# A change to a kernel

A Trainium2 kernel in Tile. Each change is traced through the code before it is run; then its result is given, and at the end why.

## The inputs

From the reference program:

~~~python
D_MODEL = 1024
BATCH = 1
SEQ = 256
DEPTH = 2
N_A = DEPTH // 2
N_B = DEPTH - N_A
CONV_WIDTH = 31
N_HEADS = 8
HEAD_DIM = 64
V_DIM = 2 * HEAD_DIM
QK_WIDTH = 2 * N_HEADS * HEAD_DIM
V_WIDTH = N_HEADS * V_DIM
N_BUCKETS = 32
MAX_DISTANCE = 128
Q_BLOCK = 128
N_EXPERTS = 16
N_GROUPS = 4
EXPERTS_PER_GROUP = N_EXPERTS // N_GROUPS
TOP_K = 2
D_EXPERT = 512
ALPHA = (2.0 * DEPTH) ** 0.25
BETA = (8.0 * DEPTH) ** -0.25
LN_EPS = 1e-5
DEPTH_2 = 1
N_META = 16
SSD_HEAD_DIM = 64
SSD_INNER = D_MODEL
SSD_HEADS = SSD_INNER // SSD_HEAD_DIM
SSD_GROUPS = 2
SSD_STATE = 128
SSD_CONV = 4
CHUNK = 128
SB_HEAD_DIM = 64
SB_WIDTH = D_MODEL
SB_HEADS = SB_WIDTH // SB_HEAD_DIM
MIX_WIDTH = SSD_INNER + SB_WIDTH
D_FF = 256 * ((8 * D_MODEL // 3 + 255) // 256)
FFN_CONV = 3
EPS = 1e-6
XBC_WIDTH = SSD_INNER + 2 * SSD_GROUPS * SSD_STATE
OFF_Z = 0
OFF_XBC = OFF_Z + SSD_INNER
OFF_DT = OFF_XBC + XBC_WIDTH
OFF_Q = OFF_DT + SSD_HEADS
OFF_K = OFF_Q + SB_WIDTH
OFF_V = OFF_K + SB_WIDTH
def setup_inputs(seed=0):
    out = dict(first_inputs(seed))
    for name, value in second_inputs(seed + 1).items():
        if name != "x":
            out[name + "_2"] = value
    return out
def setup_inputs(seed=0):
    import zlib
    import numpy as np
    out = dict(_drawn_inputs(seed))
    spreads = {}
    factors = {'b_subln_g': 2.852, 'ssd_conv_b_2': 6.832, 'ffn_conv_b_2': 8.0}
    for name, (base, spread) in spreads.items():
        noise = np.random.default_rng([zlib.crc32(name.encode()), seed]).standard_normal(out[name].shape)
        drawn = base * np.exp(spread * noise) if base else spread * noise
        out[name] = __import__('jax').numpy.asarray(drawn.astype(out[name].dtype))
    for name, factor in factors.items():
        out[name] = (out[name] * factor).astype(out[name].dtype)
    return out
~~~

## The kernel

This version passes the check below. Parts that the changes do not touch are left out, as marked.

~~~python
import math
from contextlib import ExitStack
import ml_dtypes
import numpy as np
import concourse.bass as bass
import concourse.tile as tile
from concourse import mybir
F32 = mybir.dt.float32
FR = mybir.dt.float32r
BF16 = mybir.dt.bfloat16
I32 = mybir.dt.int32
AF = mybir.ActivationFunctionType
ALU = mybir.AluOpType
AX = mybir.AxisListType
P = 128
D = 1024
KT = D // P
T = 256
TB = T // P
# ... lines 20 to 24 left out
NE = 16
NG = 4
EG = 4
DE = 512
# ... lines 29 to 47 left out
TAPS = 4
# ... lines 49 to 55 left out
NM = L - M0
# ... lines 57 to 63 left out
COL_AT = {}
# ... lines 65 to 69 left out
ROWS = [("b_pw2", D), ("mix_g0", D), ("mix_b0", D), ("ffn_g0", D), ("ffn_b0", D), ("mix_g1", D), ("mix_b1", D),
        ("ffn_post", D), ("router_b", NE), ("dt_bias", 16), ("a_log", 16), ("lam", 256)]
ROW_AT = {}
# ... lines 73 to 77 left out
def shape_constants():
# ... lines 79 to 82 left out
    return {
        "m": {"ident": np.eye(P), "iota": np.broadcast_to(1 + np.arange(CAP), (P, CAP)), "tie": np.broadcast_to(tie.reshape(1, 16), (P, 16))},
        "mb": {"before": i[:, None] < i[None, :], "ones_b": np.ones((P, P))},
        "e": {"tri": i[:, None] <= i[None, :], "mean": np.full((P, P), 1.0 / D), "ntri": -(i[:, None] >= i[None, :]).astype(np.float32),
# ... lines 87 to 105 left out
CST, CST_AT = {}, {}
# ... lines 107 to 115 left out
def pack(I):
# ... lines 117 to 120 left out
    a["xT"] = x.T.reshape(KT, P, T).transpose(1, 0, 2)
# ... lines 122 to 145 left out
    c["router_w"] = g["router_w"].reshape(KT, P, NE).transpose(1, 0, 2).reshape(P, -1)
    c["groups"] = (np.arange(P)[:, None] % 32 == np.arange(NE)[None, :]).astype(np.float32)
# ... lines 148 to 175 left out
    for l in range(DEPTH):
        us = []
        for p in range(NE // 2):
            for nm in ("moe_w_gate", "moe_w_up", "moe_w_down"):
                ua = [units_q(g[nm][l][2 * p + s]) for s in range(2)]
                for h in range(2):
                    for c in (slice(0, 1024), slice(1024, 2048)):
# ... lines 183 to 185 left out
    a["wk"] = units_p(g["w_kv"][:, :D], order)
    a["wq"] = units_p(g["b_w_q"][0], order)
    a["wv"] = np.concatenate([units_q(g["w_kv"][:, D + 512 * h:D + 512 * (h + 1)]) for h in range(2)])
# ... lines 189 to 195 left out
    a["wout"] = np.concatenate([units_p(wo2[D:], range(KT)), units_p(wo2[:D], range(KT))])
# ... lines 197 to 199 left out
class Net:
    LAG = LAGS[0]
    def __init__(self, tc, I, out, dbg=None):
        self.tc = tc
        self.nc = tc.nc
        self.I = I
# ... lines 206 to 209 left out
        self.live = []
# ... lines 211 to 215 left out
        self.held = {}
# ... lines 217 to 222 left out
        self.held[name] = pool.tile(list(src.shape), BF16 if name[-1] == "b" else F32, name=name)
        dma(self.held[name], src)
    def col(self, name, j=0, n=1):
        g, at = COL_AT[name]
        return self.held[f"cols_{g}"][:, at + j:at + j + n]
    def cst(self, name):
        g, at, n = CST_AT[name]
        return self.held[f"cst_{g}"][:, at:at + n]
    def row(self, name, pool, tag, late=False):
        at, n = ROW_AT[name]
        t = pool.tile([P, n], F32, tag=tag, name=f"row_{name}")
        src = self.I["rows"]
        (self.load if late else self.nc.scalar.dma_start)(t, bass.AP(tensor=src.tensor, offset=src.offset + at, ap=[[0, P], [1, n]]))
# ... lines 236 to 238 left out
    def bank(self, name):
        return self.ps.tile([P, 512], F32, tag="ps", name=name)
    def pool(self, ctx, name, bufs, side="right", **k):
        return ctx.enter_context(self.tc.tile_pool(name=name, bufs=bufs, side=side, reuse_waits="tile", **k))
    def order(self, phases):
        plan = []
        add = lambda nm, *ix: plan.extend((nm, i) for i in ix)
# ... lines 246 to 253 left out
        if "D" in phases:
# ... lines 255 to 267 left out
        t = self.rings[ring].tile([P, 2, 1024], F32, tag="unit", name=f"u_{nm}_{i}")
# ... lines 269 to 295 left out
    def after(self, ins, prev):
        self.tc.add_manual_dep(ins.ins, prev.ins.name, mybir.DependencyInfo(mybir.DependencyClass.NoSync, mybir.DependencyReason.DATA), reason="order")
        return ins
    def expect(self, label, prev, engines=(mybir.EngineType.PE,)):
# ... lines 300 to 302 left out
        self.tc.add_manual_dep(hint, prev.ins.name, mybir.DependencyInfo(mybir.DependencyClass.NoSync, mybir.DependencyReason.DATA), reason="order")
# ... lines 304 to 307 left out
    def warm(self, n):
        pw = self.bank("warm")
        for _ in range(n):
            m = self.nc.tensor.matmul(pw, self.warm_b, self.warm_b[:, 0:1].to_broadcast([P, 512]), start=True, stop=True)
            self.tc.keep_in_program_order(m)
    def split_half(self, w, s, lo=None, pin=None):
        nc = self.nc
        w = w[s]
        h = self.wsp.tile([P, 1024], FR, tag="wh", name="wh")
        l = self.wsp.tile([P, 1024], FR, tag="wl", name="wl")
        c = nc.scalar.activation(h, w, AF.Copy)
        if pin:
            self.after(c, pin)
        self.n_half += 1
        eng = lo or (nc.gpsimd if self.n_half % 2 else nc.vector)
        if lo == "both":
            for eng, c in ((nc.vector, slice(0, 512)), (nc.gpsimd, slice(512, 1024))):
                eng.tensor_tensor(l[:, c], w[:, c], h[:, c].bitcast(F32), ALU.subtract)
        else:
            eng.tensor_tensor(l, w, h.bitcast(F32), ALU.subtract)
# ... lines 328 to 330 left out
        mm(ps, lh, rh, start=first, stop=False)
        mm(ps, lh, rl, start=False, stop=False)
        mm(ps, ll, rh, start=False, stop=last)
# ... lines 334 to 368 left out
    def normalize(self, src, dst, name, table=None):
        nc = self.nc
        mv = self.tiny.tile([P, TB, 2], F32, tag="bnmv", name=f"mv_{name}")
        for tb in range(TB):
# ... lines 373 to 383 left out
        for tb in range(TB):
            c = slice(tb, tb + 1)
            nc.vector.tensor_scalar(dst[tb][:, :512], src[tb][0], mv[:, tb, 0:1], r[:, c], op0=ALU.subtract, op1=ALU.mult)
# ... lines 387 to 389 left out
    def to_fm(self, src, evac, name):
        nc = self.nc
        for i in range(KT // 2):
            bank = self.bank(f"fm_{name}{i}").rearrange("p (j t) -> p j t", j=2)
            for tb in range(TB):
                for j in range(2):
                    nc.tensor.transpose(bank[:, j, tb * P:(tb + 1) * P], src[tb][:, (2 * i + j) * P:(2 * i + j + 1) * P], self.ident)
# ... lines 397 to 401 left out
    def build(self, phases="ABCDE"):
        tc, nc = self.tc, self.nc
        self.order(phases)
        with ExitStack() as ctx:
# ... lines 406 to 416 left out
            self.yy = self.pool(cy, "yy", 1)
# ... lines 418 to 443 left out
            if "D" in phases:
# ... lines 445 to 459 left out
    def inject(self, name):
        xs = [self.act.tile([P, D], F32, tag=f"xacc{tb}", name=f"inj_{name}{tb}") for tb in range(TB)]
        for tb in range(TB):
# ... lines 463 to 467 left out
    def first_loads(self, between=lambda: None):
        nc = self.nc
        if self.plan and self.plan[0][0] == "pw1":
            for q in range(4):
                nc.sync.dma_start(self.xT[:, 2 * q:2 * q + 2], self.I["xT"][:, 2 * q:2 * q + 2])
# ... lines 473 to 477 left out
        self.ident = self.cst("ident")
        self.rbias = self.row("router_b", self.const, "router_b")
    def rel_bias(self, pool):
# ... lines 481 to 490 left out
        nc.scalar.dma_start(self.vecd, vec.unsqueeze(1).to_broadcast([NH, P, 384]))
    def open_a(self, late, early):
# ... lines 493 to 498 left out
        self.xT = self.pe1.tile([P, KT, T], F32, tag="big0", name="xT")
    def phase_a(self, late, early, c3):
        nc = self.nc
        a, a2, e1, e2, e4 = self.pl, self.pl2, self.pe1, self.pe2, self.pe4
        xT = self.xT
        PADW = CW - 1
        xh = a.tile([P, KT, T], FR, tag="ah", name="xh")
        xl = a.tile([P, KT, T], FR, tag="al", name="xl")
# ... lines 507 to 512 left out
        for q in range(4):
            s = slice(2 * q, 2 * q + 2)
            if q in XH_ACT:
                nc.scalar.activation(xh[:, s], xT[:, s], AF.Copy)
            else:
                nc.vector.tensor_copy(xh[:, s], xT[:, s])
            nc.vector.tensor_tensor(xl[:, s], xT[:, s], xh[:, s].bitcast(F32), ALU.subtract)
# ... lines 520 to 525 left out
        AT = [0] + [CONV_SHARED + i * CW for i in range(NPE - 1)]
        hph = e1.tile([P, NPE, PADW + T], FR, name="hph")
        hpl = e1.tile([P, NPE, PADW + T], FR, name="hpl")
        NW = AT[-1] + CW
        wch = e1.tile([P, NW], FR, name="wch")
        wcl = e1.tile([P, NW], F32, name="wcl")
        for at, j, n in ((0, CONV_PE[0], CONV_SHARED), (CONV_SHARED, CONV_PE[1], NW - CONV_SHARED)):
            taps = self.col("w_dw", j * CW, n)
            nc.gpsimd.tensor_copy(wch[:, at:at + n], taps)
            nc.gpsimd.tensor_tensor(wcl[:, at:at + n], taps, wch[:, at:at + n].bitcast(F32), ALU.subtract)
        def diags():
            n = 0
            for i in range(NPE):
                for k in range(0, taps_of(i), TAPS):
                    t = e4.tile([P, 2, TAPS, P], FR, tag="dg", name=f"dg{i}_{k}")
                    at, m = AT[i] + k, min(TAPS, taps_of(i) - k)
                    for s, w in enumerate((wch.bitcast(F32), wcl)):
                        if n < DIAGS or n % 2:
                            for q in range(m):
                                d = nc.scalar.activation(t[:, s, q], self.ident, AF.Copy, scale=w[:, at + q:at + q + 1])
                                if n == 0 and s == 0 and q == 0:
                                    self.tc.keep_in_program_order(d)
                        else:
                            nc.gpsimd.tensor_tensor(t[:, s, :m], self.ident.unsqueeze(1).to_broadcast([P, m, P]),
                                                    w[:, at:at + m].unsqueeze(2).to_broadcast([P, m, P]), ALU.mult)
                    n += 1
                    yield t
        def split_h(j):
            i = CONV_PE.index(j)
            nc.scalar.activation(hph[:, i], hp[:, j], AF.Copy)
            nc.gpsimd.tensor_tensor(hpl[:, i], hp[:, j], hph[:, i].bitcast(F32), ALU.subtract)
# ... lines 557 to 566 left out
        res = [self.act.tile([P, D], F32, tag=f"xacc{tb}", name=f"res{tb}") for tb in range(TB)]
        n = [self.act.tile([P, D], F32, tag=f"x{tb}", name=f"n{tb}") for tb in range(TB)]
        for j in range(KT):
# ... lines 570 to 581 left out
            sg = e2.tile([P, T], F32, tag="sg", name=f"sg{j}")
            nc.scalar.activation(sg, pb[:, 0], AF.Sigmoid, bias=self.col("b_pw1", KT + j))
            nc.vector.scalar_tensor_tensor(hp[:, j, PADW:], pb[:, 1], self.col("b_pw1", j), sg, op0=ALU.add, op1=ALU.mult)
# ... lines 585 to 587 left out
        bp2 = self.row("b_pw2", self.yy, "yl", late=True)
        for tb in range(TB):
            self.load(res[tb], self.I["x"][tb * P:(tb + 1) * P])
        for i, j in enumerate(CONV_PE):
            pc = self.bank(f"cv{j}")[:, :T]
            n_taps = taps_of(i)
            for c in range(0, n_taps, TAPS):
                t = dg.pop(0) if dg else next(dgs)
                for k in range(c, min(c + TAPS, n_taps)):
                    s = slice(k, k + T)
# ... lines 598 to 605 left out
        for tb in range(TB):
            halves.append([self.bank(f"ty{tb}{h}") for h in range(2)])
            for j in range(KT):
                nc.tensor.transpose(halves[tb][j // 4][:, j % 4 * P:(j % 4 + 1) * P], y[:, j, tb * P:(tb + 1) * P], self.ident)
        self.warm(W["a"])
        self.normalize(halves, n, "a", AF.Silu)
# ... lines 612 to 614 left out
        sh = a.tile([P, KT, T], FR, tag="ah", name="sh")
        sl = a.tile([P, KT, T], FR, tag="al", name="sl")
        def evac(j, pt):
            s = a2.tile([P, T], F32, tag="sil", name=f"sil{j}")
            nc.scalar.activation(s, pt, AF.Silu, bias=self.col("a_b", j), scale=self.col("a_g", j))
            nc.vector.tensor_copy(sh[:, j], s)
            nc.vector.tensor_tensor(sl[:, j], s, sh[:, j].bitcast(F32), ALU.subtract)
        self.to_fm(n, evac, "s")
        for tb in range(TB):
# ... lines 624 to 633 left out
    def proj_q(self, nm, units, ah, al, done, pp=None, lo=None):
        pp = pp or [[self.bank(f"{nm}_{tb}{nh}") for nh in range(2)] for tb in range(TB)]
        k0 = 0
        for u in units:
            w = self.unit(nm, u)
            hl = {}
            steps = [(kk, tb, nh) for kk in range(2) for tb in range(TB) for nh in range(2)]
            if u == KT // 2 - 1:
                steps.sort(key=lambda x: x[1:])
            for kk, tb, nh in steps:
# ... lines 644 to 648 left out
                s = slice(nh * 512, nh * 512 + 512)
                t = slice(tb * P, tb * P + P)
# ... lines 651 to 654 left out
    def mix_rows(self, l, late=True):
        return [self.row(f"mix_{c}{l}", self.yy, t, late) for c, t in (("g", "yh"), ("b", "yl"))]
    def moe(self, l, n, gname, bname, last_rings, rows):
        nc = self.nc
        with ExitStack() as ctx:
            b1 = self.pool(ctx, f"mb1_{l}", 1)
            b2 = self.pool(ctx, f"mb2_{l}", 2)
            self.LAG = LAGS[1]
            self.retire = {r: f"moe{l}" for r in last_rings}
            xacc = n
            xnh, xnl = [], []
            for tb in range(TB):
                xnh.append(self.act.tile([P, D], FR, tag=f"x{tb}", name=f"nh_{l}{tb}"))
                xnl.append(b1.tile([P, D], FR, tag=f"nl{tb}", name=f"nl_{l}{tb}"))
                nc.scalar.activation(xnh[tb], n[tb], AF.Copy)
            g_row, b_row = rows
            x1T = b1.tile([P, KT, T], F32, tag="xe", name=f"x1T{l}")
            def evac(j, pt):
                d = x1T[:, j]
                if j // 2 % 2 == 0:
                    nc.vector.tensor_scalar(d, pt, self.col(gname, j), self.col(bname, j), op0=ALU.mult, op1=ALU.add)
                else:
                    nc.scalar.activation(d, pt, AF.Identity, bias=self.col(bname, j), scale=self.col(gname, j))
            self.to_fm(n, evac, f"x1T{l}")
            lg = self.bank(f"lg{l}")
            for k in range(KT):
                r = slice(32 * (k % 4), 32 * (k % 4) + 32)
                nc.tensor.matmul(lg[r, :T], self.col("router_w", NE * k, 32), x1T[:, k], start=k < 4, stop=k >= 4)
            lgs = b1.tile([P, T], F32, tag="h", name=f"lgs{l}")
            nc.scalar.activation(lgs, lg[:, :T], AF.Copy)
            pa = self.bank(f"aff{l}")
            for tb in range(TB):
                nc.tensor.matmul(pa[:, tb * NE:(tb + 1) * NE], lgs[:, tb * P:(tb + 1) * P], self.col("groups", 0, NE), start=True, stop=True)
            aff = b1.tile([P, TB, NE], F32, name=f"affs{l}")
            nc.scalar.activation(aff, pa[:, :TB * NE].rearrange("p (t e) -> p t e", t=TB), AF.Sigmoid)
# ... lines 690 to 696 stand in the diff
                for tb in range(TB):
# ... lines 698 to 706 stand in the diff
                        c = slice(j * P, (j + 1) * P)
                        for tb in range(TB):
                            sel = st[:, tb].rearrange("p e s -> p (e s)")
                            i0 = nc.tensor.matmul(px[:, k], xnh[tb][:, c], sel, start=tb == 0, stop=False)
                            if g:
                                self.after(i0, self.upped)
                            nc.tensor.matmul(px[:, k], xnl[tb][:, c], sel, start=False, stop=tb == TB - 1)
                        if k:
# ... lines 715 to 733 stand in the diff
                self.upped = nc.tensor.matmul(ps[64:128], b, rb, start=first, stop=last)
            def both(i, k):
                return [w.rearrange("p (k n) -> p k n", k=k) for w in self.unit(f"moe{l}", i)]
            def up(p, q, xe, name):
                ps = self.bank(f"{name}{l}{p}")
                for h in range(2):
                    for s in range(2):
                        wa, wb = both(12 * p + 4 * q + 2 * h + s, 2)
                        for kk in range(2):
                            k = 4 * h + 2 * s + kk
                            o = P * (p % 2)
                            col2(ps, xe[:, k, o:o + 64], xe[:, k, o + 64:o + 128], wa[:, kk], wb[:, kk], k == 0, k == KT - 1)
                return ps
            def combine(yh, yl, sT, p, last=None, tbs=range(TB)):
                pin = (lambda ins: self.after(ins, self.upped)) if last and p < 7 or tbs == [0] else lambda ins: None
                for tb in tbs:
                    for nh in range(2):
                        pc = last[tb][nh] if last else self.bank(f"pc{l}{p}{tb}{nh}")
                        s = slice(nh * 512, nh * 512 + 512)
                        pin(nc.tensor.matmul(pc, sT[:, tb], yh[:, s], start=not last, stop=False))
                        pin(nc.tensor.matmul(pc, sT[:, tb], yl[:, s], start=False, stop=not last or p == 7))
# ... lines 755 to 762 stand in the diff
                self.after(nc.vector.scalar_tensor_tensor(xacc[tb], n[tb], ALPHA, g_row, op0=ALU.mult, op1=ALU.mult), self.taken)
                nc.vector.scalar_tensor_tensor(xacc[tb], b_row, ALPHA, xacc[tb], op0=ALU.mult, op1=ALU.add)
            prev = sums = None
            def split(tb, high, low, eng):
                xh, xl = [self.act.tile([P, D], FR, tag=t, name=f"x{c}_{l}{tb}") for c, t in (("h", high), ("l", low))]
                nc.scalar.activation(xh, xacc[tb], AF.Copy)
                eng.tensor_tensor(xl, xacc[tb], xh.bitcast(F32), ALU.subtract)
                return xh, xl
            def residual(tb, xh, xl):
                for nh in range(2):
                    s = slice(nh * 512, (nh + 1) * 512)
                    nc.tensor.matmul(sums[tb][nh], identr, xh[:, s], start=True, stop=False)
                    nc.tensor.matmul(sums[tb][nh], identr, xl[:, s], start=False, stop=False)
            for p in range(8):
                if p == 7:
                    parts = split(0, "x0", "x1", nc.gpsimd)
                pg = up(p, 0, xe, "pg")
                if p == 7:
                    sums = [[self.bank(f"sum{l}{tb}{nh}") for nh in range(2)] for tb in range(TB)]
                    residual(0, *parts)
# ... lines 783 to 806 stand in the diff
                for k in range(4):
                    nc.tensor.transpose(pt[:, k], h[:, k * P:(k + 1) * P], self.ident)
# ... lines 809 to 816 stand in the diff
                    for kk in range(2):
                        wa, wb = both(12 * p + 8 + 2 * hh + kk, 1)
                        k = 2 * hh + kk
                        for nh in range(2):
                            s = slice(nh * 512, nh * 512 + 512)
                            col2(py[nh], hT[:, k, 0:64], hT[:, k, 64:128], wa[:, 0, s], wb[:, 0, s], k == 0, k == 3)
                yh = self.yy.tile([P, D], FR, tag="yh", name=f"yh{l}{p}")
                yl = self.yy.tile([P, D], FR, tag="yl", name=f"yl{l}{p}")
                for nh in range(2):
                    s = slice(nh * 512, nh * 512 + 512)
                    nc.scalar.activation(yh[:, s], py[nh], AF.Copy, scale=gc)
                    nc.vector.scalar_tensor_tensor(yl[:, s], py[nh], gc, yh[:, s].bitcast(F32), op0=ALU.mult, op1=ALU.subtract)
                prev = (yh, yl, sT, p)
            combine(*prev, sums)
            if f"y{2 * l + 1}0" in self.dbg:
                for tb in range(TB):
                    t = self.act.tile([P, D], F32, tag=f"xacc{tb}", name=f"d_{l}{tb}")
                    for nh in range(2):
                        nc.vector.tensor_copy(t[:, nh * 512:(nh + 1) * 512], sums[tb][nh])
                    self.dump(f"y{2 * l + 1}{tb}", t)
        self.LAG = LAGS[0]
        return [self.act.tile([P, D], F32, tag=f"xacc{tb}", name=f"y_{l}{tb}") for tb in range(TB)], sums
    def rank(self, pool, v, n, name):
        nc = self.nc
        g = v.shape[1]
        vi = v.unsqueeze(2).to_broadcast([P, g, n, n])
        vj = v.unsqueeze(3).to_broadcast([P, g, n, n])
        tie = self.cst("tie").rearrange("p (j i) -> p j i", j=4)[:, :n, :n].unsqueeze(1).to_broadcast([P, g, n, n])
        d = pool.tile([P, g, n, n], F32, tag="h", name=f"rkd_{name}")
        nc.vector.tensor_tensor(d, vi, vj, ALU.subtract)
        nc.vector.tensor_tensor(d, d, tie, ALU.is_ge)
        rk = pool.tile([P, g, n], F32, tag=f"rk{g}", name=f"rk_{name}")
        nc.vector.tensor_reduce(rk, d, AX.X, ALU.add)
        return rk
    def route(self, l, b1, aff):
        nc = self.nc
        t1 = lambda name, shape, dt=F32, tag=None: b1.tile(shape, dt, tag=tag or name, name=f"{name}{l}")
        sel = t1("sel", [P, TB * NG, EG])
        nc.vector.tensor_tensor(sel.rearrange("p (t g) e -> p t (g e)", t=TB), aff, self.rbias.unsqueeze(1).to_broadcast([P, TB, NE]), ALU.add)
        rk = self.rank(b1, sel, EG, f"e{l}")
        top = t1("top", [P, TB * NG, EG])
        nc.vector.scalar_tensor_tensor(sel, rk, 1.5, sel, op0=ALU.is_lt, op1=ALU.mult)
        gs = t1("gs", [P, TB, NG])
        nc.vector.tensor_reduce(gs.rearrange("p t g -> p (t g)"), sel, AX.X, ALU.add)
        nc.vector.tensor_scalar(top, rk, 1.5, None, op0=ALU.is_lt)
        rg = self.rank(b1, gs, NG, f"g{l}")
        mask = t1("mask", [P, TB, NE], tag="sel")
        maskb = t1("maskb", [P, TB, NE], BF16)
        for m in (maskb, mask):
            nc.vector.scalar_tensor_tensor(m.rearrange("p t (g e) -> p (t g) e", g=NG), rg.rearrange("p t g -> p (t g)").unsqueeze(2).to_broadcast([P, TB * NG, EG]),
                                           0.5, top, op0=ALU.is_lt, op1=ALU.mult)
        pp = self.bank(f"pos{l}")
        nc.tensor.matmul(pp[:, 0:16], self.cst("before"), maskb[:, 0], start=True, stop=True)
        nc.tensor.matmul(pp[:, 16:32], self.cst("ones_b"), maskb[:, 0], start=True, stop=False)
        nc.tensor.matmul(pp[:, 16:32], self.cst("before"), maskb[:, 1], start=False, stop=True)
        nc.tensor.matmul(pp[:, 32:48], self.cst("ones_b"), maskb[:, 0], start=True, stop=False)
        nc.tensor.matmul(pp[:, 32:48], self.cst("ones_b"), maskb[:, 1], start=False, stop=True)
        nmf = t1("nmf", [P, 1])
        nc.vector.tensor_reduce(nmf, pp[:, 32:48], AX.X, ALU.max)
        nmax = t1("nmax", [P, 1], I32)
        nc.vector.tensor_copy(nmax, nmf)
        posm = t1("posm", [P, TB, NE])
        nc.vector.scalar_tensor_tensor(posm, pp[:, 0:32].rearrange("p (t e) -> p t e", t=TB), 1.0, mask, op0=ALU.add, op1=ALU.mult)
        self.warm(W["pos"][l])
        gates = t1("gates", [P, TB, NE])
        nc.vector.tensor_tensor(gates, aff, mask, ALU.mult)
        gsum = t1("gsum", [P, TB])
        nc.vector.tensor_reduce(gsum, gates, AX.X, ALU.add)
        nc.vector.reciprocal(gsum, gsum)
        nc.vector.tensor_tensor(gates, gates, gsum.unsqueeze(2).to_broadcast([P, TB, NE]), ALU.mult)
        return posm, nmax, gates
    def overflow(self, l, b1, xnh, xnl, identr, gname, bname, posm, gates, nmax, xacc):
        nc, tc = self.nc, self.tc
        units = self.I[f"moe{l}"]
        def chunk(p, i, kk):
            i, kk = i - i % 2 + kk // 2, i % 2 * 2 + kk % 2
            w = self.yy.tile([P, D], F32, tag="yl", name="ovw")[:, :512]
            nc.sync.dma_start(w, units[bass.ds(p * 12 + i, 1), :, kk * 512:(kk + 1) * 512].rearrange("o p n -> p (o n)"))
            return w
        count = nc.values_load(nmax[0:1, 0:1], min_val=0, max_val=T)
        with tc.If(count > CAP, label=f"over{l}"):
            gov = b1.tile([P, TB, NE], F32, tag="top", name=f"gov{l}")
            nc.vector.scalar_tensor_tensor(gov, posm, CAP + 0.5, gates, op0=ALU.is_gt, op1=ALU.mult)
            for tb in range(TB):
                xT = b1.tile([P, KT, P], F32, tag="xe", name="ovx")
                for h in range(2):
                    pt = self.bank("ovt").rearrange("p (k s) -> p k s", k=4)
                    for k in range(4):
                        j = 4 * h + k
                        c = slice(j * P, (j + 1) * P)
                        nc.tensor.matmul(pt[:, k], xnh[tb][:, c], identr, start=True, stop=False)
                        nc.tensor.matmul(pt[:, k], xnl[tb][:, c], identr, start=False, stop=True)
                        nc.vector.tensor_scalar(xT[:, j], pt[:, k], self.col(gname, j), self.col(bname, j), op0=ALU.mult, op1=ALU.add)
                with tc.For_i(0, NE // 2) as p:
                    for s in range(2):
                        pq = []
                        for q in range(2):
                            ps = self.bank(f"ov{q}")
                            for k in range(KT):
                                nc.tensor.matmul(ps, xT[:, k], chunk(p, 4 * q + 2 * (k // 4) + s, k % 4), start=k == 0, stop=k == KT - 1)
                            pq.append(ps)
                        hh = self.yy.tile([P, 2, DE], F32, tag="yh", name="ovh")
                        h, hT = hh[:, 0], hh[:, 1].rearrange("p (k s) -> p k s", k=4)
                        nc.scalar.activation(h, pq[0], AF.Silu)
                        nc.vector.tensor_tensor(h, h, pq[1], ALU.mult)
                        pt = self.bank("ovt").rearrange("p (k s) -> p k s", k=4)
                        for k in range(4):
                            nc.tensor.transpose(pt[:, k], h[:, k * P:(k + 1) * P], self.ident)
                        nc.vector.tensor_copy(hT, pt)
                        for nh in range(2):
                            ps = self.bank("ovy")
                            for k in range(4):
                                nc.tensor.matmul(ps, hT[:, k], chunk(p, 8 + 2 * (k // 2) + s, 2 * (k % 2) + nh), start=k == 0, stop=k == 3)
                            x = xacc[tb][:, nh * 512:(nh + 1) * 512]
                            nc.vector.scalar_tensor_tensor(x, ps, gov[:, tb, s:s + 1], x, op0=ALU.mult, op1=ALU.add)
                    sh = b1.tile([P, NE - 2], F32, tag="sel", name="ovsh")
                    nc.vector.tensor_copy(sh, gov[:, tb, 2:])
                    nc.vector.tensor_copy(gov[:, tb, :NE - 2], sh)
    def attention(self, n, c3):
# ... lines 936 to 940 left out
        if self.vecd is None:
# ... lines 942 to 944 left out
        g_row = self.row("ffn_g0", self.yy, "yh")
        b_row = self.row("ffn_b0", self.yy, "yl")
        top = ExitStack()
        ex = self.pool(top, "pcx", 1)
        xh = ex.tile([P, KT, T], FR, name="cxh")
        xl = ex.tile([P, KT, T], FR, name="cxl")
        def evac(j, pt):
            t = e4.tile([P, 384], F32, tag="e", name=f"xt{j}")[:, :T]
            self.moved = nc.scalar.activation(t, pt, AF.Identity, bias=self.col("ffn_b0", j), scale=self.col("ffn_g0", j))
            nc.vector.tensor_copy(xh[:, j], t)
            (nc.gpsimd if j in (1, 3, 5) else nc.vector).tensor_tensor(xl[:, j], t, xh[:, j].bitcast(F32), ALU.subtract)
# ... lines 956 to 964 left out
        xacc = n
        def dense(nm, u, done):
# ... lines 967 to 977 left out
            if nm == "wk":
                done(slice(0, 2), pb)
        V = [e1.tile([P, D], F32, name=f"V{tb}") for tb in range(TB)]
        def values(nh):
            pp = [self.bank(f"wv{nh}{tb}") for tb in range(TB)]
            for u in range(2):
                w = self.unit("wv", 2 * nh + u)
                for s in range(2):
                    wh, wl = [t.rearrange("p (k m) -> p k m", k=2) for t in self.split_half(w, s)]
                    for kk in range(2):
                        k = 4 * u + 2 * s + kk
                        for tb in range(TB):
                            t = slice(tb * P, tb * P + P)
# ... lines 991 to 1004 left out
        def scores(u, kt, qt):
            bt = bias(u)
            pbs = {}
            for b in range(2):
                for hh in range(2):
                    pbs[hh, b] = self.bank(f"sc{u}{hh}{b}")
                for q in range(2):
                    for hh in range(2):
                        r = slice(64 * hh, 64 * hh + 64)
# ... lines 1014 to 1021 left out
            for b in range(2):
                for hh in range(2):
# ... lines 1024 to 1028 left out
                    nc.vector.tensor_reduce(m[:, 0:1], e[:, :256], AX.X, ALU.max, negate=True)
                    nc.vector.tensor_reduce(m[:, 1:2], e[:, 256:], AX.X, ALU.max, negate=True)
# ... lines 1031 to 1033 left out
            for hh in range(2):
# ... lines 1035 to 1037 left out
                for i, s in enumerate((slice(0, 256), slice(256, 384))):
# ... lines 1039 to 1043 left out
        def flipped(u, ps):
            pTs = []
            for hh in range(2):
                pt = self.bank(f"pT{u}{hh}")
                for i in range(3):
                    nc.tensor.transpose(pt[:, i * P:(i + 1) * P], ps[hh][:, i * P:(i + 1) * P], self.ident)
                pT = e2.tile([P, 384], F32, tag="pT", name=f"pTs{u}{hh}")
                nc.scalar.activation(pT, pt[:, :384], AF.Copy)
                pTs.append(pT)
            return pTs
        def attend(u, pTs):
            po = self.bank(f"av{u}").rearrange("p (q h d) -> p q h d", q=2, h=2)
            for hh in range(2):
                pT = pTs[hh]
                vs = slice((2 * u + hh) * P, (2 * u + hh + 1) * P)
# ... lines 1059 to 1068 left out
            nc.vector.tensor_tensor(o.rearrange("p q h d -> p (q h) d"), po.rearrange("p q h d -> p (q h) d"),
                                    r.unsqueeze(2).to_broadcast([P, 4, P]), ALU.mult)
            return o
        def finish(u, o):
            pt = self.bank(f"oT{u}").rearrange("p (h t) -> p h t", h=2)
            for hh in range(2):
                for q in range(2):
                    nc.tensor.transpose(pt[:, hh, q * P:(q + 1) * P], o[:, q, hh], self.ident)
            s = slice(2 * u, 2 * u + 2)
            nc.scalar.activation(oh[:, s], pt, AF.Copy, scale=gl)
            nc.vector.scalar_tensor_tensor(ol[:, s], pt, gl, oh[:, s].bitcast(F32), op0=ALU.mult, op1=ALU.subtract)
        kq = project(0)
        self.tc.keep_in_program_order(nc.vector.tensor_tensor(lpp, lp[:, :, 0], lp[:, :, 1], ALU.mult))
        nc.vector.tensor_reduce(le, lpp, AX.X, ALU.add)
        nc.scalar.activation(le, le, AF.Exp)
        nc.vector.tensor_tensor(nlam, le[:, 1:2], le[:, 0:1], ALU.subtract)
# ... lines 1085 to 1088 left out
        for tb in range(TB):
            self.tc.keep_in_program_order(nc.vector.scalar_tensor_tensor(xacc[tb], n[tb], ALPHA, g_row, op0=ALU.mult, op1=ALU.mult))
            nc.vector.scalar_tensor_tensor(xacc[tb], b_row, ALPHA, xacc[tb], op0=ALU.mult, op1=ALU.add)
        oh = a.tile([P, NH, T], FR, tag="coh", name="coh")
        ol = a.tile([P, NH, T], FR, tag="col", name="col")
# ... lines 1094 to 1110 left out
        add = lambda tb, nh, pp: nc.vector.tensor_tensor(
            xacc[tb][:, nh * 512:(nh + 1) * 512], pp, xacc[tb][:, nh * 512:(nh + 1) * 512], ALU.add)
# ... lines 1113 to 1124 left out
        self.norm_rows(xacc, "l1", AF.Sigmoid)
        late.close()
        self.open_ring(c3, "ring4", RING4)
        return xacc
    def second(self, n):
        tc, nc = self.tc, self.nc
        self.flush()
        with ExitStack() as ctx:
# ... lines 1133 to 1141 left out
            xih = e1.tile([P, KT, L], FR, tag="xih", name="xih")
            xil = e1.tile([P, KT, L], FR, tag="xil", name="xil")
# ... lines 1144 to 1147 left out
    def tile_p(self, wh, wl, pb, rh, rl, at, n):
        wh, wl = [t.rearrange("p (k m) -> p k m", k=KT) for t in (wh, wl)]
        for k in range(KT):
            self.mm3(pb, wh[:, k], wl[:, k], rh[:, k, at:at + n], rl[:, k, at:at + n], k == 0, k == KT - 1)
    def mixer(self, ctx, n, hT, xih, xil, e1):
# ... lines 1153 to 1172 left out
        def evac(j, pt):
            self.moved = nc.scalar.activation(hT[:, j, NMETA:], pt, AF.Identity, bias=self.col("fin_b", j), scale=self.col("fin_g", j))
            nc.vector.tensor_scalar(xih[:, j], hT[:, j], self.col("mix_pre", j), None, op0=ALU.mult)
            nc.vector.scalar_tensor_tensor(xil[:, j], hT[:, j], self.col("mix_pre", j), xih[:, j].bitcast(F32), op0=ALU.mult, op1=ALU.subtract)
# ... lines 1177 to 1194 left out
        wdh = s1.tile([P, KT, 16], FR, name="wdh")
        wdl = s1.tile([P, KT, 16], FR, name="wdl")
        wd = self.col("w_dt", 0, KT * 16).rearrange("p (k n) -> p k n", k=KT)
        nc.vector.tensor_copy(wdh, wd)
        nc.vector.tensor_tensor(wdl, wd, wdh.bitcast(F32), ALU.subtract)
        def dense(done, at=0, n=L, nm="win", rhs=None):
# ... lines 1201 to 1210 left out
            self.tile_p(wh, wl, pb, rh, rl, at, n)
# ... lines 1212 to 1214 left out
        VT = s1.tile([P, 3, D], F32, name="VT")
        def conv(t, dst):
            def done(pb):
# ... lines 1218 to 1224 left out
                st["silu"] = nc.scalar.activation(dst, pb, AF.Silu)
# ... lines 1226 to 1233 left out
        def vtrans(j):
            pv = self.bank(f"vt{j}")
            for b, at in enumerate(ROWS_AT):
                nc.tensor.transpose(pv[:, b * P:(b + 1) * P], vfs[j][:, at:at + P], self.ident)
            nc.scalar.activation(VT[:, :, j * P:(j + 1) * P], pv[:, :3 * P].rearrange("p (b d) -> p b d", b=3), AF.Copy)
        st = {}
# ... lines 1240 to 1243 left out
        def rms_h():
# ... lines 1245 to 1250 left out
            for c, at in enumerate(ROWS_AT):
                mm(pm[:, L + c:L + c + 1], sqa[:, at:at + P], self.cst("mean")[:, 0:1], start=True, stop=True)
# ... lines 1253 to 1257 left out
        def ssd_dt():
# ... lines 1259 to 1266 left out
            for c, at in enumerate(ROWS_AT):
                nc.tensor.transpose(pd[:, c * SH:(c + 1) * SH], df[:, at:at + P], self.ident[:SH, :SH])
            x, u, s, q = f3("dtx"), f3("dtu"), f3("dts"), f3("dtq")
            v = nc.vector
            v.tensor_tensor(x, pd[:, :3 * SH].rearrange("p (c h) -> p c h", c=3), st["rt"].unsqueeze(2).to_broadcast([P, 3, SH]), ALU.mult)
            v.tensor_tensor(x, x, db.unsqueeze(1).to_broadcast([P, 3, SH]), ALU.add)
# ... lines 1273 to 1276 left out
        def ssd_dt2():
# ... lines 1278 to 1289 left out
            v.tensor_tensor(dt, dt, self.cst("last").unsqueeze(2).to_broadcast([P, 3, SH]), ALU.mult)
            v.scalar_tensor_tensor(Adt, dt, -1.0, al.unsqueeze(1).to_broadcast([P, 3, SH]), op0=ALU.mult, op1=ALU.mult)
# ... lines 1292 to 1308 left out
        def ssd_exp():
            st["exp"] = nc.scalar.preload_act_table_set("natural_log_exp_and_others")
            self.after(st["exp"], st["silu"])
# ... lines 1312 to 1315 left out
        def btrans():
            pb = self.bank("pBT").rearrange("p (c g n) -> p c g n", c=2, g=2)
            for c in range(2):
                for g in range(2):
                    nc.tensor.transpose(pb[:, c, g], BC[:, g, c * P:(c + 1) * P], self.ident)
            nc.scalar.activation(BT, pb, AF.Copy)
        def cbmat():
            for g in range(2):
                pc = self.bank(f"pcb{g}")[:, :NM]
                for at, (q, w) in zip(ROWS_AT, QC):
                    mm(pc[:, q:q + w], BC[:, g, at:at + P], BC[:, 2 + g, q + M0:q + M0 + w], start=True, stop=True)
                for c, (q, w) in enumerate(QC):
                    nc.vector.tensor_tensor(CB[:, g, q:q + w], pc[:, q:q + w], tri[:, TRI_AT[c]:TRI_AT[c] + w], ALU.mult)
        Xdt = s1.tile([P, 3, D], F32, name="Xdt")
        Xdd = [self.act.tile([P, D], F32, tag=f"x{c}", name=f"Xdd{c}") for c in range(2)]
        def xtrans(j):
            px = self.bank(f"pxs{j}")
            for c, at in enumerate(ROWS_AT):
                nc.tensor.transpose(px[:, c * P:(c + 1) * P], xs[:, j, at:at + P], self.ident)
            s = slice(j * P, (j + 1) * P)
            hs = slice(2 * j, 2 * j + 2)
            nc.vector.tensor_tensor(Xdt[:, :, s].rearrange("p c (h d) -> p c h d", h=2), px[:, :3 * P].rearrange("p (c h d) -> p c h d", c=3, h=2),
                                    dt[:, :, hs].unsqueeze(3).to_broadcast([P, 3, 2, 64]), ALU.mult)
        def xdecay(j):
            s = slice(j * P, (j + 1) * P)
            hs = slice(2 * j, 2 * j + 2)
            for c in range(2):
                nc.gpsimd.tensor_tensor(Xdd[c][:, s].rearrange("p (h d) -> p h d", h=2), Xdt[:, c, s].rearrange("p (h d) -> p h d", h=2),
                                        dec[:, c, hs].unsqueeze(2).to_broadcast([P, 2, 64]), ALU.mult)
        prev = [self.act.tile([P, D], F32, tag=f"xacc{c}", name=f"prev{c}") for c in range(2)]
        def states(g):
            s = slice(512 * g, 512 * g + 512)
# ... lines 1348 to 1350 left out
            nc.scalar.activation(prev[0][:, s], ps[0], AF.Copy)
            v3 = lambda t: t.rearrange("p (h d) -> p h d", h=8)
            nc.vector.tensor_tensor(v3(prev[1][:, s]), v3(ps[0]), cdec[:, 8 * g:8 * g + 8].unsqueeze(2).to_broadcast([P, 8, 64]), ALU.mult)
            nc.vector.tensor_tensor(prev[1][:, s], ps[1], prev[1][:, s], ALU.add)
        tiles = [(8, BC[:, 0]), (9, BC[:, 1]), (10, BC[:, 2]), (11, BC[:, 3])] + [(t, xs[:, t]) for t in range(KT)]
# ... lines 1356 to 1372 left out
        for t in range(21):
            if t == 20:
                dense(qkdone(0, 0), at=M0, n=NM)
            elif t < 3:
# ... lines 1377 to 1379 left out
                elif t == 2:
# ... lines 1381 to 1391 left out
        oh = s1.tile([P, KT, NM], FR, name="soh")
        ol = s1.tile([P, KT, NM], FR, name="sol")
# ... lines 1394 to 1400 left out
        def ssd_head(h):
# ... lines 1402 to 1406 left out
            self.after(nc.scalar.activation(E, E, AF.Exp), st["exp"])
            if i == 0:
                yd[j] = self.bank(f"yd{j}")
                for c, (q, w) in enumerate(QC[1:]):
                    mm(yd[j][:, q + YO:q + YO + w], prev[c][:, j * P:(j + 1) * P], BC[:, 2 + g, q + M0:q + M0 + w], start=True, stop=True)
                eA = s2.tile([P, W2], F32, tag="eA", name=f"eA{j}")
                for e in range(2):
                    r = slice(64 * e, 64 * e + 64)
                    self.after(nc.scalar.activation(eA[r], a[r, e, NM - W2:], AF.Exp), st["exp"])
# ... lines 1416 to 1428 left out
        nones = s1.tile([P, P], FR, name="nones_r")
        nc.vector.tensor_copy(nones, self.cst("nones"))
        ntri = s1.tile([P, P], FR, name="ntri_r")
        nc.vector.tensor_copy(ntri, self.cst("ntri"))
        zs, ws = {}, {}
        parts = e1.tile([P, KT, NM], FR, tag="mixT", name="zparts").rearrange("p k n -> p (k n)")[:, :4 * NZ].rearrange("p (h s n) -> p h s n", h=2, s=2)
        def sb_scores(j):
            qT, kT = qk[j, 0], qk[j, 1]
            add = dict(start=False, stop=True, skip_group_check=True)
            rows = [slice(64 * i, 64 * i + 64) for i in range(2)]
            z2 = [self.bank(f"z{2 * j + i}") for i in range(2)]
            for at, (q, w), n in zip(ROWS_AT, ((0, N1), (N1, N2), (N1 + N2, N3)), (0, P - M0, 2 * P - M0)):
                for z, r in zip(z2, rows):
                    mm(z[:, q:q + w], kT[r, at:at + P], qT[r, n:NM], **(add if q else dict(start=True, stop=True)))
            out = []
            for i, z in enumerate(z2):
# ... lines 1445 to 1456 left out
                nc.vector.tensor_tensor(el, e, eh.bitcast(F32), ALU.subtract)
                out.append((eh, el))
            return out
        def sb_sum(h, e):
# ... lines 1461 to 1466 left out
            for x in e:
                mm(z[:, N1 - N2:N1 + N2].rearrange("p (r n) -> p r n", r=2)[:, :, N2 - N3:], nones, x[:, N1 + N2:].unsqueeze(1).to_broadcast([P, 2, N3]), **add)
            w = ws[h] = s2.tile([P, NZ], F32, tag="zw", name=f"zw{h}")
            nc.scalar.activation(w, z[:, :NZ], AF.Exp)
        def sb_out(j):
            po = self.bank(f"sbo{j}")[:, :NM]
            for c, (q, at, n) in enumerate(((0, 0, N1), (P - M0, N1, N2), (2 * P - M0, N1 + N2, N3))):
                for i in range(2):
                    h = 2 * j + i
                    mm(po[64 * i:64 * i + 64, q:NM], VT[:, c, h * 64:h * 64 + 64], ws[h][:, at:at + n], start=c == 0, stop=c == 2)
            nc.scalar.activation(oh[:, j], po, AF.Copy, scale=self.col("sb_g", j))
            nc.vector.scalar_tensor_tensor(ol[:, j], po, self.col("sb_g", j), oh[:, j].bitcast(F32), op0=ALU.mult, op1=ALU.subtract)
# ... lines 1479 to 1484 left out
        def zdone(j):
            def done(pb):
                if pb is not None:
                    zraw(j)(pb)
                zf = st["z", j]
                st["silu"] = nc.scalar.activation(zf, zf, AF.Silu)
# ... lines 1491 to 1495 left out
        for j in range(KT):
# ... lines 1497 to 1500 left out
            for i in range(2):
                if j < KT - 1:
                    dense(qkdone(j + 1, i), **({} if i else dict(at=M0, n=NM)))
                else:
                    dense(zraw(i), at=M0, n=NM)
                if i:
                    ssd_out(j, Ms)
                elif j:
# ... lines 1509 to 1516 left out
        dense(late.append, at=M0, n=NM)
        sb_out(KT - 1)
        self.dump("ysb", oh.bitcast(F32))
        self.preload(AF.Silu)
# ... lines 1521 to 1529 left out
        yh, yl = xih[:, :, :NM], xil[:, :, :NM]
# ... lines 1531 to 1558 left out
    def ffn(self, hT, mixT, e1):
        nc = self.nc
        with ExitStack() as ctx:
# ... lines 1562 to 1587 left out
            def back(tb, h):
                pt = self.bank(f"hm{tb}{h}")
# ... lines 1590 to 1679 left out
    I = {}
    for name, v in arrays.items():
        I[name] = nc.dram_tensor(f"in_{name}", v.shape, mybir.dt.from_np(v.dtype), kind="ExternalInput").ap()
# ... lines 1683 to 1687 left out
~~~

## The check

Each version is built for the chip and then run in the instruction-level simulator with its race detector on. The run must end, and the outputs must be finite and agree with the reference within bounds. A version can fail by a data race, a semaphore race, a deadlock, NaN or inf, wrong values, a read of memory that it has not written, or a refusal by the build. The simulator fills memory that was never written with NaN and refuses most reads of bytes that still belong to an earlier tile. Tile gives a tile its slot at its first write; tiles of one tag take their slots in the order in which the code first writes them, while other ready work may be reordered; a deadlock over slots is found when the kernel is built.

## Change 1, to the kernel above

~~~diff
--- before.py
+++ after.py
@@ -690,7 +690,13 @@
             self.warm(W["lg"])
             for tb in range(TB):
                 self.tc.keep_in_program_order(nc.vector.tensor_tensor(xnl[tb], n[tb], xnh[tb].bitcast(F32), ALU.subtract))
+            idg = b1.tile([P, TB, P + 2 * NE], FR, name=f"idg{l}")
+            identr = idg[:, 0, :P]
+            nc.gpsimd.tensor_copy(idg[:, :, :P], self.ident.unsqueeze(1).to_broadcast([P, TB, P]))
             posm, nmax, gates = self.route(l, b1, aff)
+            gate_hl = idg[:, :, P:].rearrange("p t (e s) -> p t e s", s=2)
+            nc.vector.tensor_copy(gate_hl[:, :, :, 0], gates)
+            nc.vector.tensor_tensor(gate_hl[:, :, :, 1], gates, gate_hl[:, :, :, 0].bitcast(F32), ALU.subtract)
             sTs = b1.tile([P, 2, TB, P], FR, tag="sT", name=f"sT{l}")
             def select(g):
                 st = b1.tile([P, TB, 4, CAP], FR, tag="S", name=f"S{l}{g}")
@@ -698,9 +704,10 @@
                     nc.vector.tensor_tensor(st[:, tb], self.cst("iota").unsqueeze(1).to_broadcast([P, 4, CAP]),
                                             posm[:, tb, 4 * g:4 * g + 4].unsqueeze(2).to_broadcast([P, 4, CAP]), ALU.is_equal)
                 return st
-            def gather(g, st):
-                xe = b1.tile([P, KT, 2 * P], F32, tag="xe", name=f"xe{l}{g}")
-                for i in range(KT // 2):
+            def gather(g, st, steps=range(KT // 2), xe=None):
+                if xe is None:
+                    xe = b1.tile([P, KT, 2 * P], F32, tag="xe", name=f"xe{l}{g}")
+                for i in steps:
                     px = self.bank(f"px{l}{g}{i}").rearrange("p (k s) -> p k s", k=2)
                     for k in range(2):
                         j = 2 * i + k
@@ -715,19 +722,21 @@
                             nc.scalar.activation(xe[:, j], px[:, k], AF.Identity, bias=self.col(bname, j), scale=self.col(gname, j))
                         else:
                             self.taken = nc.vector.tensor_scalar(xe[:, j], px[:, k], self.col(gname, j), self.col(bname, j), op0=ALU.mult, op1=ALU.add)
+                            if i == 0:
+                                self.first_taken = self.taken
                 return xe
             def slots(p, st):
-                pt = self.bank(f"pst{l}{p}")
+                pt = self.bank(f"pst{l}{p}")[:, :TB * (P + 2 * NE)].rearrange("p (t s) -> p t s", t=TB)
                 sT = sTs[:, p % 2]
                 q = 2 * (p % 2)
                 gc = b2.tile([P, 1], F32, tag="gc", name=f"gc{l}{p}")
                 for tb in range(TB):
-                    nc.tensor.transpose(pt[:, tb * P:(tb + 1) * P], st[:, tb, q:q + 2].rearrange("p e s -> p (e s)").bitcast(F32), self.ident)
+                    nc.tensor.matmul(pt[:, tb], st[:, tb, q:q + 2].rearrange("p e s -> p (e s)"), idg[:, tb], start=True, stop=True)
+                nc.vector.tensor_copy(sT, pt[:, :, :P])
                 for e in range(2):
-                    for tb in range(TB):
-                        nc.tensor.matmul(pt[64 * e:64 * e + 64, TB * P:TB * P + 1], st[:, tb, q + e].bitcast(F32), gates[:, tb, 2 * p + e:2 * p + e + 1], start=tb == 0, stop=tb == TB - 1)
-                nc.vector.tensor_copy(sT, pt[:, :TB * P].rearrange("p (t s) -> p t s", t=TB))
-                nc.vector.tensor_copy(gc, pt[:, TB * P:TB * P + 1])
+                    r = slice(64 * e, 64 * e + 64)
+                    at = P + 4 * p + 2 * e
+                    nc.vector.tensor_reduce(gc[r], pt[r, :, at:at + 2], AX.XY, ALU.add)
                 return sT, gc
             def col2(ps, a, b, ra, rb, first, last):
                 nc.tensor.matmul(ps[0:64], a, ra, start=first, stop=last)
@@ -755,8 +764,6 @@
                         if not last:
                             nc.vector.tensor_tensor(xacc[tb][:, s], pc, xacc[tb][:, s], ALU.add)
             st = select(0)
-            identr = b1.tile([P, P], FR, name=f"identr{l}")
-            nc.vector.tensor_copy(identr, self.ident)
             self.preload(AF.Silu)
             xe = gather(0, st)
             for tb in range(TB):
@@ -783,24 +790,26 @@
                     parts = split(1, "xacc0", "x0", nc.vector)
                 if p == 1:
                     self.expect(f"over{l}", self.upped)
-                if p > 1:
-                    sg[p] = slots(p, st)
+                    combine(*prev)
                 pu = up(p, 1, xe, "pu")
                 if p == 7:
                     residual(1, *parts)
+                if p % 2 and p < 7:
+                    st = select(p // 2 + 1)
+                if p == 1:
+                    self.overflow(l, b1, xnh, xnl, identr, gname, bname, posm, gates, nmax, xacc)
                 h = b1.tile([P, DE], F32, tag="h", name=f"h{l}{p}")
                 nc.scalar.activation(h, pg, AF.Silu)
                 if p == 7:
                     self.preload("natural_log_exp_and_others")
-                nc.vector.tensor_tensor(h, h, pu, ALU.mult)
+                if p != 1:
+                    nc.vector.tensor_tensor(h, h, pu, ALU.mult)
                 if p == 0:
-                    sg = {q: slots(q, st) for q in range(2)}
+                    sg = {0: slots(0, st)}
                 elif p % 2 and p < 7:
-                    st = select(p // 2 + 1)
+                    xe = gather(p // 2 + 1, st, range(3 if p == 1 else 4))
                     if p == 1:
-                        combine(*prev)
-                        self.overflow(l, b1, xnh, xnl, identr, gname, bname, posm, gates, nmax, xacc)
-                    xe = gather(p // 2 + 1, st)
+                        self.after(nc.vector.tensor_tensor(h, h, pu, ALU.mult), self.first_taken)
                 else:
                     combine(*prev, sums, [0])
                 pt = self.bank(f"pht{l}{p}").rearrange("p (k s) -> p k s", k=4)
@@ -809,8 +818,14 @@
                 hT = b1.tile([P, 4, P], F32, tag="h", name=f"hT{l}{p}")
                 nc.scalar.activation(hT[:, 0:2], pt[:, 0:2], AF.Copy)
                 nc.vector.tensor_copy(hT[:, 2:4], pt[:, 2:4])
+                if p == 0:
+                    sg[1] = slots(1, st)
+                elif p == 1:
+                    gather(1, st, range(3, 4), xe)
                 if p > 1:
                     combine(*prev, sums, range(TB) if p % 2 and p < 7 else [1])
+                if 0 < p < 7:
+                    sg[p + 1] = slots(p + 1, st)
                 sT, gc = sg.pop(p)
                 py = [self.bank(f"py{l}{p}{nh}") for nh in range(2)]
                 for hh in range(2):
~~~

### Trace

1. Hunks in order.
- H1: new FR tile `idg` [128, 2, 160] in b1; `identr` becomes `idg[:, 0, :P]`; GpSimd fills columns 0:128, VectorE fills 128:160 through `gate_hl`.
- H2: `gather` takes `steps` and an existing `xe` (tag "xe").
- H3: `first_taken` recorded; `slots` issues two FR matmuls into 320 columns of bank `pst`, then a copy and two `tensor_reduce` into `gc`.
- H4: the old `identr` tile is removed.
- H5: at p==1 `combine`, `select(1)` and `overflow` move earlier, the product `h*pu` moves after gather steps 0 to 2; `slots(p)` leaves the loop top.
- H6: `slots(1)` after `hT` at p==0, gather step 3 at p==1, `slots(p+1)` for p 1 to 6.

2. Who writes `idg` before it is read? `tensor_copy(idg[:, :, :P], ...)` covers columns 0:128 of both tb. `gate_hl[..., 0]` and `[..., 1]` cover the even and odd columns of 128:160. All three precede `slots(0)`. GpSimd writing FR from SBUF to SBUF matches `nc.gpsimd.tensor_copy(wch[...], taps)`. Expert e' sits at columns 128+2e' (high) and 129+2e' (low). `at = P + 4p + 2e` = 128+2(2p+e): p=0 gives 128, 130; p=7, e=1 gives 158:160, inside 160. `identr` is fully written, so `residual` and `overflow` read the identity.

3. Shapes in `slots`. The old rows `64*e:64*e+64` and `xe` width 2P = 4·CAP give CAP = 64. `lhsT` is [128, 128] FR, `rhs` is [128, 160] FR, and the output has 128 partitions. The bank holds 320 fp32, under 512. Both matmuls have `start=True`: the second clears the bits of the bank, not the data (the Trainium skill, "PSUM — Partial Sum Buffer"), and nothing accumulates, so tb 0 survives. The selector is 0/1, so `sT` is exact. The reduce over XY adds high and low over both tb; a slot holds a token from one tb only, so `gc` is the gate. It has one PSUM input, and input and output start on the same partition, 0 or 64.

4. Is `st` the right group at each `slots`? `slots(0)`, `slots(1)` use group 0 at p=0. `select(1)` at p=1 serves `slots(2)` (p=1, q=0) and `slots(3)` (p=2, q=2). `select(2)` at p=3 serves 4 and 5; `select(3)` at p=5 serves 6 and 7. Each old `st` has its last reader before the next `select`.

5. Is `sTs[:, p%2]` overwritten early? `slots(p+1)` replaces sT of p-1. At p=1, `combine(*prev)` of pair 0 is written before `slots(2)`. At p=2, `combine(..., [0])` and `combine(..., [1])` precede `slots(3)`; at p=3 the combine over `range(TB)` precedes `slots(4)`. Program order holds and Tile tracks the write after read. Tag "gc" has two slots: gc(p+1) needs gc(p-1) released, whose readers are the `yh`/`yl` writes of trip p-1, already earlier.

6. Tag "xe", one slot. At p=1, `up(1,1)` reads xe0, then `overflow` takes `xT`, then gather takes xe1. Steps 0 to 2 write j=0..5, step 3 writes j=6,7 into the same `xe` before `up(2,0)`. The old order had the same sequence of tiles, and coverage is complete.

7. The block `tc.If(count > CAP)` now stands between `pu = up(1,1)` and the Silu that reads `pg`. An If block is scheduled as one unit, so instructions after it cannot interleave. `pg` and `pu` therefore hold two banks across it; in the old order both were consumed before it. `sums` does not exist until p==7; `combine` with `last=None` takes `pc` banks that are read and released before the block. Inside, `ovt` is used alone, then `ov0`, `ov1` together, then `ovt`, `ovy`, each released after its read. The peak is 2 held plus 2 or 3. The depth of the "ps" pool is left out; at p==7 the passing code holds four `sums` plus `pg` and `pu`, so it is at least 6. The block fits.

8. Other slots across the block. Formerly `h` (tag "h") was live there; now it is first written afterwards. `st` of group 1 was live before too. `overflow` takes "yh" and "yl" from `self.yy` (one slot): pair 0's readers, `combine(*prev)`, are still ahead of it. "top" and "sel" are free since `route`. The weight ring's handling in `unit` is left out; `up(1,1)` preceded the block in both versions.

9. `combine` at p==1 has `last=None` and `tbs=range(TB)`; `range(2) == [0]` is false, so no pin applies. It adds into `xacc` after the ALPHA scaling and before `overflow`, as before.

10. Can the new edge close a cycle? The product waits on `first_taken`, the VectorE evacuation of step 0, k=0, and both are on VectorE in program order. That evacuation needs bank `px..0`, `st` and the "xe" slot. With `pu` held and `pg` freed by the Silu, at least five banks remain. Gather matmuls are pinned after `self.upped`, the last matmul of `pu`, which is earlier. The "xe" slot depends on `pu` matmuls and the block only. Nothing there waits on the product. The second gather call has steps=[3], so it does not reset `first_taken`, and its pin target is unchanged. `h` is written by the Silu, multiplied, then read by the transposes in code order.

11. `hT` shares tag "h" with one slot: it waits for the transposes of `h`, which wait for the product, and no new instruction holds that tag. `self.taken` for the ALPHA scaling is consumed before the loop.

12. Bank conflicts and banks at late trips. All readers of `pst` are now on VectorE, and Tile serialises them against TensorE. The two matmuls use the full array, one row tile. `slots(7)` runs at p=6, so p==7 needs one bank less than before. Lines 755 to 762 are partly left out.

13. Space. `idg` is 2·160·4 = 1280 bytes per partition against 512 for the old `identr`: growth of 768 bytes; the total cannot be formed. FR outputs with stride 2 start at multiples of 4 bytes. The Trainium skill does not say whether FR matmuls limit the moving width; 160 is even and the output starts at partition 0.

14. Weighing. No printed line leads to a failure. The riskiest new access is the pair `pg`, `pu` held across the If block, closed by the bank count and by `sums = [...]` standing under `if p == 7`; next is the early write of `sTs` in `slots(p + 1, st)`, closed by the `combine` lines before it. Residual risk lies in SBUF room and left-out scheduling code. The forecast is a pass.

Verdict before the run: it passes the check (chance of passing: 77 in 100).

### Result

The version deadlocked.

~~~text
DeadlockException: Deadlock detected!
Tile S02_2748 (needed by I-2749, InstTensorTensor from kernel.py::704) is waiting for a slot of tag 'S' of pool 'mb1_0' (bufs=1); all of that tag's slots are held by S01_2035.
Tile ovt_2056 (needed by I-2052, BassTileConditionalBlock from kernel.py::912) is waiting for a slot of tag 'ps' of pool 'ps' (bufs=8); only 1 of that tag's slots is held (by pu01_2010), but this control-flow block can't start until as many are free as its body uses.
Tile u_moe0_39_2558 (needed by I-2559, InstDMACopy from kernel.py::276) is waiting for a slot of tag 'unit' of pool 'ring1' (bufs=3); all of that tag's slots are held by u_moe0_20_1874, u_moe0_35_2017, u_moe0_38_2552.
Tile u_moe0_40_2564 (needed by I-2565, InstDMACopy from kernel.py::276) is waiting for a slot of tag 'unit' of pool 'ring2' (bufs=8); all of that tag's slots are held by u_moe0_21_1880, u_moe0_22_1887, u_moe0_23_1893, u_moe0_24_1899, u_moe0_25_1905, u_moe0_32_1981, u_moe0_33_1987, u_moe0_34_2011.
Tile u_moe0_45_2601 (needed by I-2602, InstDMACopy from kernel.py::276) is waiting for a slot of tag 'unit' of pool 'ring3' (bufs=2); all of that tag's slots are held by u_moe0_26_1938, u_moe0_27_1944.
Tile u_moe0_47_2614 (needed by I-2615, InstDMACopy from kernel.py::276) is waiting for a slot of tag 'unit' of pool 'ring5' (bufs=4); all of that tag's slots are held by u_moe0_28_1950, u_moe0_29_1956, u_moe0_30_1969, u_moe0_31_1975.
Tile u_moe0_55_2705 (needed by I-2706, InstDMACopy from kernel.py::276) is waiting for a slot of tag 'unit' of pool 'ring4' (bufs=2); all of that tag's slots are held by u_moe0_36_2023, u_moe0_37_2029.
If the tiles on a line above must be live at the same time, raise bufs= for their tag or give some of them another tag.
  line 1699, in kernel: with tile.TileContext(nc) as tc:
~~~

## Trying a fix

The message says the block `over0` wants a free `ps` slot for `ovt`; of 8 only one is held, by `pu01`, yet the block waits until as many are free as its body uses, so that one bank stops it. The only reader of `pu01` is the product `h*pu`, which the change pins with `self.after(..., self.first_taken)`. `first_taken` is the first evacuation of `gather(1)` into a new "xe" tile, whose slot follows the block's `xT` of the same tag. The ring is block, `xe`, `first_taken`, product, `pu01`, block. The `S` and `unit` lines likely queue behind it. A repair can let the product run before the block. `pg01` is not held, so the Silu already passed the block; the unpinned product can follow it, with `overflow` staying where the change put it.

~~~diff
--- before.py
+++ after.py
@@ -723,6 +723,4 @@
                         else:
                             self.taken = nc.vector.tensor_scalar(xe[:, j], px[:, k], self.col(gname, j), self.col(bname, j), op0=ALU.mult, op1=ALU.add)
-                            if i == 0:
-                                self.first_taken = self.taken
                 return xe
             def slots(p, st):
@@ -803,12 +801,9 @@
                 if p == 7:
                     self.preload("natural_log_exp_and_others")
-                if p != 1:
-                    nc.vector.tensor_tensor(h, h, pu, ALU.mult)
+                nc.vector.tensor_tensor(h, h, pu, ALU.mult)
                 if p == 0:
                     sg = {0: slots(0, st)}
                 elif p % 2 and p < 7:
                     xe = gather(p // 2 + 1, st, range(3 if p == 1 else 4))
-                    if p == 1:
-                        self.after(nc.vector.tensor_tensor(h, h, pu, ALU.mult), self.first_taken)
                 else:
                     combine(*prev, sums, [0])
~~~

The product now needs only the Silu result and `pu`, so it can release the last bank before the block starts. The block uses no tag "h", and `h` was live across it in the passing version. The later `pht` and gather banks come after the block's banks in order and cannot take one first. What remains is the scheduler's choice of work while the block waits and the new `slots` code, neither of which has run yet. Chance of passing: 83 in 100.

The patched version passed the check.

The run confirms that the deadlock is gone once the product no longer waits for `first_taken`, and that `idg` fits and the new `slots` code agrees with the reference; the patched version was not run on a chip. It does not test the three edits apart. The patch cures the fault for the check and adds no order. It gives up the product's place after the first evacuation; `overflow` and the split gather stay.

## Why change 1 failed

The deciding rule comes from the message: this `tc.If` block starts only when as many slots of tag `ps` are free as its body uses, here all eight, whatever the peak of live tiles. The body of `overflow` calls `self.bank` 24 times, and with seven of the eight slots free the block still could not start, so it asks for the whole pool. Before the change the Silu and the product stood ahead of `overflow`, with no pin to `first_taken`. The objection is this builder rule, since the banks live at once would fit.

On a chip. The build stops while the instructions are being ordered, so no program exists and nothing reaches a chip.

The trace in hindsight. Step 7 reached the right place and closed it wrongly: "The peak is 2 held plus 2 or 3 … The block fits." It assumed that the block takes banks one by one as they free up. It noted that the old order consumed both banks before the block, then dismissed this. Counting the 24 `self.bank` calls in `overflow` would have raised the doubt.

Its claim that `pg` and `pu` are both held is also false: only the bank of `pu` was, so the Silu likely ran ahead of the block. Step 8's statement that `h` is first written after the block is then false too: code order is not the order in which ready work is placed. The patched version relies on the same freedom for the product, which still stands after `overflow` in the code.

Step 10 held the missing link: "The "xe" slot depends on `pu` matmuls and the block only. Nothing there waits on the product." The block does wait on the product, through `pu`. "At least five banks remain" was true but beside the point. Step 14 repeated step 7.

Two smaller statements are false without bearing on the fault. Step 12 calls lines 755 to 762 partly left out, but the hunk at 755 prints all eight. Step 13 finds no limit on the moving width for FR, but the Trainium skill's page "TensorE: Matmul & The Clock Gate" gives 128 by 512 for all dtypes, which 160 columns keep.

To carry over. When a change moves a `tc.If` block, moves the last reader of a tile past it or pins such a reader, count the tiles of each tag that the body allocates, not its peak. If these and the tiles of that tag live at entry come to more than the pool has, check that enough of the live tiles can be released without waiting, through data, a manual pin or tag order, on the block itself.
